# A change to a kernel

A Trainium2 kernel in raw Bass. Each change is traced through the code before it is run; then its result is given, and at the end why.

## The inputs

From the reference program:

~~~python
D_MODEL = 1024
BATCH = 1
SEQ = 256
DEPTH = 1
DEC_BATCH = 8
DEC_SEQ = 8
PAST_LEN = 2048
PAGE_SIZE = 128
SSD_INNER = 2 * D_MODEL
SSD_HEAD_DIM = 64
SSD_HEADS = SSD_INNER // SSD_HEAD_DIM
SSD_STATE = 128
SSD_GROUPS = 4
SSD_HPG = SSD_HEADS // SSD_GROUPS
CONV_K = 4
CONV_DIM = SSD_INNER + 2 * SSD_GROUPS * SSD_STATE
SSD_CHUNK = 128
GLA_HEADS = 4
GLA_KEY_DIM = D_MODEL // 2
GLA_VAL_DIM = D_MODEL
GLA_DK = GLA_KEY_DIM // GLA_HEADS
GLA_DV = GLA_VAL_DIM // GLA_HEADS
GLA_GATE_RANK = 16
GLA_TAU = 16.0
GLA_CHUNK = 64
N_EXPERTS = 16
N_EXPERT_GROUPS = 4
EXPERTS_PER_GROUP = N_EXPERTS // N_EXPERT_GROUPS
TOP_K = 2
EXPERT_FF = D_MODEL // 2
EPS = 1e-6
IN_SIZES = (SSD_INNER, CONV_DIM, SSD_HEADS, GLA_KEY_DIM, GLA_KEY_DIM, GLA_VAL_DIM, GLA_VAL_DIM,
            GLA_GATE_RANK, D_MODEL, D_MODEL)
IN_DIM = sum(IN_SIZES)
IN_OFFSETS = tuple(int(o) for o in np.cumsum(IN_SIZES)[:-1])
kernel_name = "hybrid_ssd_gla_moe_adaln_step"
~~~

The reference program's inputs, by name, type and shape:

~~~text
x_prompt: float32 [1, 256, 1024]
x_sample: float32 [8, 8, 1024]
c_prompt: float32 [1, 1024]
c_sample: float32 [8, 1024]
state_conv: float32 [1, 8, 3, 3072]
state_ssm: float32 [1, 8, 32, 64, 128]
state_gla: float32 [1, 8, 4, 128, 256]
w_ada: float32 [1, 1024, 6144]
b_ada: float32 [1, 6144]
norm1_w: float32 [1, 1024]
w_in: float32 [1, 1024, 10288]
conv_w: float32 [1, 4, 3072]
conv_b: float32 [1, 3072]
dt_bias: float32 [1, 32]
a_log: float32 [1, 32]
d_skip: float32 [1, 32]
ssd_norm_w: float32 [1, 2048]
w_ssd_br: float32 [1, 2048, 1024]
gla_gate_up: float32 [1, 16, 512]
gla_gate_b: float32 [1, 512]
gla_norm_w: float32 [1, 256]
w_gla_br: float32 [1, 1024, 1024]
merge_b: float32 [1, 2048]
w_out: float32 [1, 1024, 1024]
norm2_w: float32 [1, 1024]
w_router: float32 [1024, 16]
router_bias: float32 [16]
w_exp_gate: float32 [1, 16, 1024, 512]
w_exp_up: float32 [1, 16, 1024, 512]
w_exp_down: float32 [1, 16, 512, 1024]
final_norm_w: float32 [1024]
~~~

## The kernel

This version passes the check below. Parts that the changes do not touch are left out, as marked.

~~~python
from contextlib import ExitStack
import numpy as np
import concourse.bass as bass
from concourse import mybir
ALU = mybir.AluOpType
ACT = mybir.ActivationFunctionType
AX = mybir.AxisListType
F32 = mybir.dt.float32
U8 = mybir.dt.uint8
P = 128
D = 1024
KT = D // P
NP_, NS, ST = 256, 8, 8
NSAMP = NS * ST
T = NP_ + NSAMP
NSEQ = 1 + NS
QUAD = 32
# ... lines 18 to 32 left out
TAU = 16.0
# ... lines 34 to 47 left out
C_QS = C_EPS + 1
C_ID = C_QS + NSEQ
# ... lines 50 to 65 left out
def weight_order():
# ... lines 67 to 71 left out
    for i, c in enumerate(p2):
# ... lines 73 to 91 left out
N_CHUNK = len(ORDER)
F_SLOT = [5, 9, 14, 18]
N2 = 32
ROUTER_OS = 26
ROUTER_LOGITS = 2
# ... lines 97 to 104 stand in the diff
WIDE = BLOCKS * P
LEAD = R - 2
def build(nc, d):
    ctx = ExitStack()
    with ctx:
        def sb(name, shape, dt=F32):
            return ctx.enter_context(nc.sbuf_tensor(name, shape, dt))
# ... lines 112 to 118 left out
        hFw = sb("hF", [P, KT * T + 2 * ST])
        hF = hFw[:, 0:KT * T].rearrange("p (k t) -> p k t", t=T)
# ... lines 121 to 133 left out
        mod = sb("mod", [P, 48, NSEQ])
        modA = sb("modA", [P, KT, NSEQ])
        cF = sb("cF", [P, KT, NSEQ])
        scF = sb("scF", [P, KT, QUAD])
        rst = sb("rst", [P, T])
        cvs = sb("cvs", [P, NCONV, NS * 3])
# ... lines 140 to 146 left out
        G_SIZE = 9900
        G = sb("G", [P, G_SIZE])
# ... lines 149 to 153 left out
            def take(self, *dims, part=P):
                n = int(np.prod(dims))
                a = self.region[0:part, self.at:self.at + n]
                self.at += n
                assert self.at <= self.width, (self.at, self.width)
                if len(dims) == 2:
                    a = a.rearrange("p (a b) -> p a b", a=dims[0])
                if len(dims) == 3:
                    a = a.rearrange("p (a b c) -> p a b c", a=dims[0], b=dims[1])
                return a
# ... lines 164 to 183 left out
        tmpx.at = 14 * T
# ... lines 185 to 187 left out
        sn = ssd.take(2, NS, P)
        so = ssd.take(2, NS, P)
# ... lines 190 to 202 left out
        EB = prc.take(NS, HEADS)
        dtm = prc.take(NS, HEADS)
# ... lines 205 to 207 left out
        moe = Carve(G, G_SIZE)
        gbF = moe.take(KT, T)
        rs4 = moe.take(GROUPS, T)
        late = Carve(G, 6656)
        xT = late.take(3, D)
        gT = late.take(2, D)
        wT = late.take(D)
        gsx = late.take(KT, NSAMP)
        moe.at = late.width
        ssq = moe.take(3)
        spare = moe.take(1)
        combF = moe.take(3 * P)
        cpsS = moe.take(NSEQ)
# ... lines 221 to 228 stand in the diff
        pair = moe.take(3 * EG, 6)
        gsc = moe.take(3, EG)
        geq = moe.take(3, EG)
        gone = moe.take(3, EG)
        mx = moe.take(3, 1)
        mx2 = moe.take(3, 1)
        mb = moe.take(3, E)
        eq = moe.take(3, E)
        o12 = moe.take(6, E)
        o1, o2 = o12[:, 0:3], o12[:, 3:6]
        os_ = moe.take(4, E)
        pos = moe.take(3, 3 * E)
        comb = pos[:, 2]
        picks = moe.take(3, 3 * E)
        sel = moe.take(TOP, 9)
        cnt = moe.take(E)
        cin = moe.take(E)
        mf = moe.take(E + 1)
        meta = sb("meta", [P, E + 1], mybir.dt.int32)
        idx = sb("idx", [P, TOP, 6], mybir.dt.uint32)
        wr = sb("wr", [P, KT, QUAD])
        rb = sb("rb", [P, E])
        combB = xsF
        hT = regA[:, 2560:5632].rearrange("p (a c) -> p a c", a=3)
# ... lines 253 to 257 left out
        hF_ = hF[:, :, :].rearrange("p k t -> p (k t)")
        yE = hF_[:, 0:2 * 2 * WIDE].rearrange("p (v c) -> p v c", v=2)
        actT = hF_[:, 4 * WIDE:5 * WIDE].rearrange("p (k c) -> p k c", k=BLOCKS)
        xs01 = hF_[:, 0:2 * D].rearrange("p (a c) -> p a c", a=2)
# ... lines 262 to 275 left out
        pj = [ps("pjA"), ps("pjB")]
# ... lines 277 to 279 left out
        ident = cst[:, C_ID:C_ID + P]
        upper = cst[:, C_U:C_U + P]
        after = cst[:, C_R:C_R + P]
# ... lines 283 to 295 left out
        quads = cst[:, C_QS:C_QS + NSEQ]
        quads_e = cst[:, C_QE:C_QE + E]
        TT = [(0, P, P), (P, 2 * P, P), (NP_, T, NSAMP)]
# ... lines 299 to 315 left out
        s_rst = sem("s_rst")
# ... lines 317 to 321 left out
        s_mod = sem("s_mod")
# ... lines 323 to 400 left out
        s_rqc = sem("s_rqc")
        s_rtp = sem("s_rtp")
        s_rta = sem("s_rta")
# ... lines 404 to 415 left out
        s_ht = sem("s_ht")
        s_htc = sem("s_htc")
# ... lines 418 to 502 left out
        def _(sp):
# ... lines 504 to 622 left out
            with sp.If(few(sp)):
# ... lines 624 to 626 left out
                sp.dma_start(hT, d["xd"][2 * P:XROWS, :].rearrange("(a p) c -> p a c", p=P)).then_inc(s_xe[1], 16)
# ... lines 628 to 653 left out
            for t, (c0, c1, rows) in enumerate(TT):
                sp.wait_ge(s_f, t + 1)
                sp.dma_start(d["y"][c0:c1, :], hT[0:rows, t, :]).then_inc(s_out, 16)
# ... lines 657 to 663 left out
        def _(pe):
# ... lines 665 to 676 left out
            def ada(i, out):
                w = chunk(i)
                for k in range(KT):
                    q = k % 4 * QUAD
                    mm = pe.matmul(out[q:q + QUAD, 0:256], scF[:, k, :], w[:, k, :], start=(k < 4), stop=(k >= 4),
                                   tile_position=(0, q), skip_group_check=True)
# ... lines 683 to 685 left out
            def ada_turn(c, out):
                pe.wait_ge(s_adc, c + 1)
                for half in range(2):
                    mm = pe.matmul(out[:, half * NSEQ:(half + 1) * NSEQ],
                                      (adaS[:, c % 2, :] if c >= 8 else ada0[:, c % 4, :])[:, half * P:half * P + P],
                                   quads, start=True, stop=True)
# ... lines 692 to 711 left out
            for k in range(KT):
                q = k % 4 * QUAD
                mm = pe.matmul(b[1][q:q + QUAD, 0:T], wgl[:, k, :], hF[:, k, :], start=(k < 4), stop=(k >= 4),
                               tile_position=(0, q), skip_group_check=True)
# ... lines 716 to 736 left out
            def level(j):
# ... lines 738 to 747 left out
                left, right = (kF[:, hd, :], qF[:, hd, :]) if lv == 0 else (buf, buf)
                if size == 256:
                    pe.matmul(bank[:, 0:P], left[:, 0:P], right[:, P:2 * P], start=True, stop=True).then_inc(s_gp, 1)
# ... lines 751 to 763 left out
            def gla_read(hd):
# ... lines 765 to 767 left out
                for c in range(4):
                    mm = pe.matmul(b[4][QUAD * c:QUAD * c + QUAD, :], qg[:, 2 * ST * c:2 * ST * c + QUAD],
                                   sgi[:, 2 * c:2 * c + 2, :].rearrange("p a c -> p (a c)"), start=True, stop=True,
                                   tile_position=(0, QUAD * c))
# ... lines 772 to 793 left out
            def gla_state(hd, r):
# ... lines 795 to 798 left out
                for i in range(2):
                    rows = slice(QUAD * i, QUAD * i + QUAD)
                    mm = pe.matmul(b[2 + i], kds[rows, :], vm[rows, r, :], start=True, stop=True,
                                   tile_position=(QUAD * i, 0))
# ... lines 803 to 839 left out
            def b_turn(t):
# ... lines 841 to 845 left out
                for g in range(GROUPS):
# ... lines 847 to 849 left out
                    for c0, win in windows(bcFw, g):
                        mm = pe.matmul(b[0][c0:c0 + QUAD, g * P:g * P + P], win, ident, start=True, stop=True,
                                       tile_position=(0, c0))
                mm.then_inc(s_btr, 1)
            def cb(g):
# ... lines 855 to 859 left out
                for c0, win in windows(bcFw, g):
                    pe.matmul(b[3][c0:c0 + QUAD, NP_:T], win, bcF[:, 4 + g, NP_:T], start=True, stop=True,
                              tile_position=(0, c0))
# ... lines 863 to 866 left out
            for s in range(N2):
# ... lines 868 to 873 left out
                if s % 2:
                    pe.wait_ge(s_mod, 1 + s // 2)
# ... lines 876 to 912 left out
            def x_turn(q):
# ... lines 914 to 921 left out
                for c0, win in windows(xsFw, q):
                    mm = pe.matmul(b[0][c0:c0 + QUAD, 2 * P:3 * P], win, ident, start=True, stop=True,
                                   tile_position=(0, c0))
# ... lines 925 to 941 left out
            for q in range(PAIRS):
# ... lines 943 to 964 left out
                for j in range(2):
                    pe.matmul(b[4][:, NP_:T], yS[:, q % 2, j, :], pick[:, j, :], start=False, stop=True,
                              skip_group_check=True)
# ... lines 968 to 971 left out
                else:
                    pe.wait_ge(s_cbc, 3)
                    pe.wait_ge(s_mod, 17)
                for c in range(4):
                    rows = slice(QUAD * c, QUAD * c + QUAD)
                    mm = pe.matmul(upd[c][:, 0:2 * P], bT[rows, 2, g * P:g * P + P],
                                   xd[rows, 3:5, :].rearrange("p a c -> p (a c)"), start=True, stop=True,
                                   tile_position=(QUAD * c, 0))
# ... lines 980 to 1008 left out
            pe.wait_ge(s_mod, 17)
            for k in range(KT):
                q = k % 4 * QUAD
                mm = pe.matmul(b[0][q:q + QUAD, 0:NSEQ], wr[:, k, :], mod[:, 24 + k, :], start=(k < 4), stop=(k >= 4),
                               tile_position=(0, q), skip_group_check=True)
# ... lines 1014 to 1024 left out
            def square_sum(t):
                pe.wait_ge(s_sq, t + 1)
                mm = pe.matmul(b[0][:, 0:T], ones, rs4[:, 2 + t % 2, :], start=(t == 0), stop=(t == KT - 1),
                               skip_group_check=True)
                mm.then_inc(s_nss, 1)
            def router(ks):
                for k in ks:
                    pe.wait_ge(s_hk, 2 * k + 2)
                    q = k % 4 * QUAD
# ... lines 1034 to 1061 stand in the diff
                for half in range(2):
                    t = 2 * c + half
                    if c:
                        pe.wait_ge(s_mxv, 24 + 3 * (t - 2) + 2)
                    tile(w, half, gbF, 0, True, True)
# ... lines 1067 to 1074 left out
            router((4, 5, 6))
            square_sum(7)
            router((7,)).then_inc(s_rtq, 1)
            turn_u(0)
            pe.wait_ge(s_nsd, 2)
# ... lines 1080 to 1103 stand in the diff
            pe.matmul(ranks, upper, flat_os, start=True, stop=True)
            for t in range(1, 4):
                mm = pe.matmul(ranks[:, t * E:], ones, flat_os[:, 0:(4 - t) * E], start=False, stop=True,
                               skip_group_check=True)
            mm.then_inc(s_rank, 1)
            pe.wait_ge(s_htc, 6)
            pe.wait_ge(s_gsx, 1)
            for n in range(12):
                if n >= 4:
                    pe.wait_ge(s_tmc, n - 3)
                bank = (b[4], b[5], pj[0], pj[1])[n % 4]
                for k in range(4):
                    f = 4 * (n % 2) + k
                    if n < 6:
                        c0, c1, rows = TT[n // 2]
                        mm = pe.transpose(bank[0:rows, k * P:k * P + P], x2[:, f, c0:c1], ident)
                    elif n < 10:
                        col = vec[:, V_FIN + f:V_FIN + f + 1] if n < 8 else mod[:, 40 + f, 0:1]
                        mm = pe.matmul(bank[:, k * P:k * P + P], col.to_broadcast([P, P]), ident, start=True, stop=True)
                    else:
                        mm = pe.transpose(bank[0:NSAMP, k * P:k * P + P], gsx[:, f, :], ident)
                mm.then_inc(s_tm, 1)
            def turn_tokens(t):
                pe.wait_ge(s_xe[0] if t == 0 else s_xe[1], 16 if t == 0 else 32)
                if t:
                    pe.wait_ge(s_htc, 6 + t)
                    pe.wait_ge(s_hev, t)
                src = xs01[:, t, :] if t < 2 else hT[:, t - 2, :]
                for k in range(KT):
                    mm = pe.transpose(b[k // 4][:, (k % 4) * P:(k % 4 + 1) * P], src[:, k * P:(k + 1) * P], ident)
                mm.then_inc(s_xt2, 1)
            def tiled(bank, rows, w, first, last):
                for c in range(BLOCKS):
                    pe.matmul(bank[CAP:P, c * P:(c + 1) * P], rows(c, True), w[:, WIDE:512],
                              start=first and c == 0, stop=last, tile_position=(0, CAP), skip_group_check=True)
# ... lines 1139 to 1168 left out
            with pe.If(few(pe)):
                pe.wait_ge(s_tmc, 12)
                turn_tokens(0)
                pe.wait_ge(s_htc, 7)
# ... lines 1173 to 1253 left out
        def seqs(a):
            return a[:, NP_:T].rearrange("p (s t) -> p s t", t=ST)
        @block.scalar
        def _(act):
# ... lines 1258 to 1263 left out
            act.activation(scF[:, :, 0:NSEQ], cF[:, :, :], ACT.Silu).then_inc(s_silc, 1)
            def root(n):
                act.wait_ge(s_nss, n)
                act.activation(rst[:, :], b[0][:, 0:T], ACT.Sqrt, bias=eps, scale=1.0 / D).then_inc(s_nsd, 1)
            def ada_copy(c, src):
# ... lines 1269 to 1272 left out
                act.activation(dst[:, c % depth, :], src[:, 0:256], ACT.Copy).then_inc(s_adc, 1)
# ... lines 1274 to 1278 left out
            act.wait_ge(s_rst, 2)
            for k in range(KT // 2):
                act.activation(hF[:, k, 0:NP_], oF[:, k, 0:NP_], ACT.Identity, bias=mod[:, k, 0:1],
                               scale=modA[:, k, 0:1]).then_inc(s_mp, 1)
# ... lines 1283 to 1289 left out
            act.activation(glr[:, :], b[1][:, 0:T], ACT.Copy).then_inc(s_glrc, 1)
            def evac(g):
                tile_done(act, g)
                src = pj[g % 2][:, 0:T]
                if g < 4:
                    act.activation(qF[:, g, :], src, ACT.Copy, scale=float(GDK) ** -0.5).then_inc(s_ev, 1)
                elif g < 8:
                    act.activation(kF[:, g - 4, :], src, ACT.Copy).then_inc(s_ev, 1)
                elif g < 16:
                    if g >= 10:
                        act.wait_ge(s_vtr, g - 9)
                    act.activation(vst[:, g % 2, :], src, ACT.Copy).then_inc(s_ev, 1)
                elif g < 24:
                    act.activation(rF[:, g - 16, :], src, ACT.Copy).then_inc(s_ev, 1)
                elif g < 48:
# ... lines 1305 to 1310 left out
                    act.activation(row[:, S0:EXTW].rearrange("p (s t) -> p s t", t=SW)[:, :, 3:SW], seqs(src),
                                   ACT.Copy).then_inc(s_ev, 1)
                elif g < 64:
# ... lines 1314 to 1318 left out
                    act.activation(zF[:, g - 48, :], src, ACT.Copy).then_inc(s_ev, 1)
                elif g < 72:
                    if g == 64:
                        act.wait_ge(s_og, 1)
                    act.activation(rF[:, g - 64, :], src, ACT.Copy).then_inc(s_ev, 1)
# ... lines 1324 to 1331 left out
            act.activation(gax, gax, ACT.Exp, scale=-1.0).then_inc(s_gxa, 1)
# ... lines 1333 to 1338 left out
            for s in range(N2):
                for j in (2 * s, 2 * s + 1):
                    if j < NL * GH and j % NL:
                        hd, lv, size, n = level_of(j)
                        act.wait_ge(s_ge, 8 * hd + lv)
                        act.activation(ebuf[:, j % 2, 0:n], ebuf[:, j % 2, 0:n], ACT.Exp,
                                       scale=1.0 / TAU).then_inc(s_gexp, 1)
                if s in F_SLOT:
                    hd = F_SLOT.index(s)
                    act.wait_ge(s_kde, hd + 1)
                    act.activation(ekd, ekd, ACT.Exp, scale=1.0 / TAU).then_inc(s_kdx, 1)
# ... lines 1350 to 1352 left out
                    act.activation(eg, gF[:, hd, NP_:T], ACT.Exp, scale=1.0 / TAU).then_inc(s_kdx, 1)
                evac(16 + s)
                if s - 1 in F_SLOT:
# ... lines 1356 to 1359 left out
                    act.activation(oS, b[4][:, :].rearrange("p (a c) -> p a c", a=2), ACT.Copy).then_inc(s_ys, 1)
                if s % 2:
                    ada_copy(8 + s // 2, b[5])
                for hd in range(GH):
                    if s == F_SLOT[hd] + 2:
                        act.wait_ge(s_o, hd + 1)
                        for v in range(2):
                            act.activation(oF[:, 2 * hd + v, :], b[2 + v][:, 0:T], ACT.Copy).then_inc(s_oc, 1)
# ... lines 1368 to 1370 left out
                        act.activation(gfin, b[4][:, 0:GDV], ACT.Copy).then_inc(s_gpfc, 1)
# ... lines 1372 to 1376 left out
                if s == 21:
# ... lines 1378 to 1380 left out
                    act.activation(dta, dta, ACT.Exp, scale=-1.0).then_inc(s_dta, 1)
                    act.wait_ge(s_dta, 3)
                    act.activation(dta, dta, ACT.Ln, bias=1.0).then_inc(s_dta, 1)
                if s == 23:
# ... lines 1385 to 1391 left out
                    act.activation(csF[0:HEADS, :], b[2][0:HEADS, 0:T], ACT.Copy).then_inc(s_csa, 1)
# ... lines 1393 to 1399 left out
                if 25 <= s < 28:
                    t = s - 25
                    act.wait_ge(s_btr, t + 1)
                    act.activation(bT[:, t, :], b[0][:, :], ACT.Copy).then_inc(s_btc, 1)
# ... lines 1404 to 1420 left out
            for q in range(PAIRS):
# ... lines 1422 to 1429 left out
                for j in range(2):
                    cols = slice(64 * j, 64 * j + 64)
                    act.activation(yS[:, q % 2, :, cols], b[1][:, 0:2 * P].rearrange("p (a c) -> p a c", a=2)[:, :, cols],
                                   ACT.Copy, scale=ecs[:, 2 * q + j:2 * q + j + 1]).then_inc(s_ys, 1)
# ... lines 1434 to 1436 left out
                act.activation(fin2[:, q % 2, :], b[0][:, 3 * P:4 * P], ACT.Copy).then_inc(s_pfc, 1)
# ... lines 1438 to 1453 left out
                    act.wait_ge(s_ysm, t + 1)
                    act.activation(zF[:, 4 * t:4 * t + 4, :], xsF[:, 4 * t:4 * t + 4, :], ACT.Square).then_inc(s_ysq, 1)
            act.wait_ge(s_ynv, 4)
            act.activation(rs4, rs4, ACT.Sqrt).then_inc(s_ysd, 1)
# ... lines 1458 to 1463 stand in the diff
                if t >= 2:
                    act.wait_ge(s_nss, t)
                act.activation(rs4[:, 2 + t % 2, :], x2[:, t, :], ACT.Square).then_inc(s_sq, 1)
            act.wait_ge(s_nss, 1 + KT)
            act.activation(rst[:, :], b[0][:, 0:T], ACT.Sqrt, bias=eps, scale=1.0 / D).then_inc(s_nsd, 1)
# ... lines 1469 to 1483 stand in the diff
                rows = TT[t][2] if n < 6 else NSAMP if n >= 10 else P
                dst = xT[:, t] if n < 6 else wT if n < 8 else gT[:, t - 4]
                act.activation(dst[0:rows, half * 512:half * 512 + 512], (b[4], b[5], pj[0], pj[1])[n % 4][0:rows, :],
                               ACT.Copy).then_inc(s_tmc, 1)
            with act.If(few(act)):
                def copy_tokens(t):
                    act.wait_ge(s_xt2, t + 1)
                    act.activation(heS[:, 0:4, t * P:(t + 1) * P], b[0][:, :].rearrange("p (k c) -> p k c", k=4),
                                   ACT.Copy).then_inc(s_htc, 1)
                def rows_of(e, v, back):
                    at = act.value_load(meta[0:1, e + 1:e + 2] if isinstance(e, int) else meta[0:1, bass.ds(e + 1, 1)],
# ... lines 1495 to 1497 left out
                    act.activation(heF[:, v], rows_at(at), ACT.Copy).then_inc(s_hea, 1)
                copy_tokens(0)
                def one(e, v):
                    if isinstance(e, int) and e == 0:
# ... lines 1502 to 1504 left out
                        act.wait_ge(s_htc, 8)
# ... lines 1506 to 1509 left out
                        act.wait_ge(s_htc, 6 + XROWS // P)
# ... lines 1511 to 1518 left out
                def y_half(e, v, back):
# ... lines 1520 to 1522 left out
                    act.activation(yE[:, v].rearrange("p (b c) -> p b c", b=BLOCKS)[:, :, 0:P],
                                   pj[0][:, 0:WIDE].rearrange("p (b c) -> p b c", b=BLOCKS), ACT.Copy).then_inc(s_eya, 1)
                experts(act, one)
                y_half(E - 1, (E - 1) % 2, 0)
                for t, (c0, c1, rows) in enumerate(TT):
                    act.wait_ge(s_y12[t], 32)
                    act.activation(hT[0:rows, t, :], hT[0:rows, t, :], ACT.Copy,
                                   scale=sel[0:rows, 0, 6 + t:7 + t]).then_inc(s_w1, 1)
            with act.Else():
                act.wait_ge(s_xd, 16 * 6)
                act.wait_ge(s_ctr, 1)
                act.activation(combF[0:E, 0:T], b[2][0:E, 0:T], ACT.Copy).then_inc(s_ctc, 1)
                for e in range(E):
                    act.wait_ge(s_cbb, e + 1)
                    act.activation(combB[:, e, :], b[4 + e % 2][:, 0:T], ACT.Copy).then_inc(s_cbx, 1)
# ... lines 1538 to 1544 left out
                for n in range(6):
# ... lines 1546 to 1548 left out
                    act.activation(hT[0:rows, t, half * 512:half * 512 + 512], b[n % 2][0:rows, :],
                                   ACT.Copy).then_inc(s_ytc, 1)
            for t, (c0, c1, rows) in enumerate(TT):
# ... lines 1552 to 1555 left out
                act.activation(ssq[0:rows, t:t + 1], ssq[0:rows, t:t + 1], ACT.Sqrt, bias=eps[0:rows, :],
                               scale=1.0 / D).then_inc(s_fsd, 1)
        @block.gpsimd
        def _(pool):
            def modulate(n, src, shift):
# ... lines 1561 to 1563 left out
                pool.wait_ge(s_rst, n + 1)
# ... lines 1565 to 1578 left out
            for s in range(N2 + 1):
# ... lines 1580 to 1592 left out
                if s in F_SLOT:
# ... lines 1594 to 1600 left out
                    pool.tensor_tensor(qg[:, 0:NSAMP], qF[:, hd, NP_:T], eg, ALU.mult).then_inc(s_kdm, 1)
# ... lines 1602 to 1616 left out
                if s == 22:
                    pool.wait_ge(s_dtv, 4)
                    pool.tensor_tensor(dtm, dta[:, 2:3, :].to_broadcast([P, NS, HEADS]),
                                       seqs_m.unsqueeze(2).to_broadcast([P, NS, HEADS]), ALU.mult).then_inc(s_dtm, 1)
            for q in range(PAIRS):
                if q == 0:
# ... lines 1623 to 1631 left out
                    pool.tensor_tensor(wm, wdec[:, 3:4, :].to_broadcast([P, 2, HEADS]),
                                       half_m.unsqueeze(2).to_broadcast([P, 2, HEADS]), ALU.mult).then_inc(s_dtm, 1)
# ... lines 1634 to 1636 left out
                hs = slice(2 * q, 2 * q + 2)
# ... lines 1638 to 1642 left out
                pool.tensor_tensor(byhead(o_[:, 0:2]), byhead(x_[:, 0:2]),
                                   wdec[:, 0:2, hs].unsqueeze(3).to_broadcast([P, 2, 2, HD]), ALU.mult).then_inc(s_xdd, 1)
                pool.tensor_tensor(byhead(o_[:, 2:3]), byhead(x_[:, 0:1]),
                                   wdec[:, 2:3, hs].unsqueeze(3).to_broadcast([P, 1, 2, HD]), ALU.mult).then_inc(s_xdd, 1)
                pool.tensor_tensor(byhead(o_[:, 3:5]), byhead(x_[:, 2:3]).to_broadcast([P, 2, 2, HD]),
                                   wm[:, :, hs].unsqueeze(3).to_broadcast([P, 2, 2, HD]), ALU.mult).then_inc(s_xdd, 1)
# ... lines 1649 to 1651 left out
                pool.tensor_tensor(byhead(so[:, q % 2]), byhead(sn[:, q % 2]),
                                   EB[:, :, hs].unsqueeze(3).to_broadcast([P, NS, 2, HD]), ALU.mult).then_inc(s_sm, 1)
                if q == 1:
                    pool.wait_ge(s_onv, 13)
                    pool.wait_ge(s_sil, 1)
# ... lines 1657 to 1663 stand in the diff
                                            in_=hT[0:rows, t, :], in_offset=None).then_inc(s_xd, 16)
            with pool.If(few(pool)):
                pool.wait_ge(s_dsp, DISPATCH_STEPS)
                for v in range(2):
                    pool.wait_ge(s_yd[v], 32 * (E // 2))
                pool.wait_ge(s_xd, 16 * 6)
                for t, (c0, c1, rows) in enumerate(TT):
                    for j, dst in enumerate((hT, y2)):
# ... lines 1672 to 1682 left out
            for t, (c0, c1, rows) in enumerate(TT):
                pool.wait_ge(s_gm, t + 1)
                pool.tensor_tensor(hT[0:rows, t, :], hT[0:rows, t, :], xT[0:rows, t, :], ALU.add).then_inc(s_x3, 1)
        def masked_cb(dve, g):
            dve.wait_ge(s_cb, g + 1)
            o_ = cbm[:, g % 2, :]
            dve.tensor_tensor(o_[:, 0:NP_].rearrange("p (a c) -> p a c", a=2), b[3][:, 0:NP_].rearrange("p (a c) -> p a c", a=2),
                              upper.unsqueeze(1).to_broadcast([P, 2, P]), ALU.mult).then_inc(s_cbc, 1)
# ... lines 1691 to 1693 left out
        def _(dve):
            nv = Chain(dve, s_nv)
            st = Chain(dve, s_set)
            dve.memset(qg[:, NSAMP:], 0.0)
# ... lines 1698 to 1704 left out
            def norm(n, done):
                dve.wait_ge(s_nsd, n)
                dve.reciprocal(rst[:, :], rst[:, :]).then_inc(s_rst, 1)
                dve.wait_ge(s_rst, done)
# ... lines 1709 to 1719 left out
            dve.tensor_tensor(oF[:, :, :], oF[:, :, :], rst[:, :].unsqueeze(1).to_broadcast([P, KT, T]),
                              ALU.mult).then_inc(s_rst, 1)
            dve.wait_ge(s_ld0, 16)
            dve.wait_ge(s_adt, 8)
            dve.tensor_tensor(mod[:, 0:16, :], b[5][:, 0:16 * NSEQ].rearrange("p (a b) -> p a b", b=NSEQ),
                              vec[:, 0:16].unsqueeze(2).to_broadcast([P, 16, NSEQ]), ALU.add).then_inc(s_mod, 1)
            dve.wait_ge(s_mod, 1)
            scales(8, V_N1)
            dve.wait_ge(s_rst, 2)
# ... lines 1729 to 1742 left out
            for v in range(8):
# ... lines 1744 to 1746 left out
                dve.tensor_copy(vT[0:NSAMP, 2, v * P:v * P + P], b[4][0:NSAMP, 2 * P:3 * P]).then_inc(s_vcp, 1)
# ... lines 1748 to 1818 left out
            for s in range(N2 + 1):
# ... lines 1820 to 1838 left out
                for hd in range(GH):
                    if s == F_SLOT[hd] + 1:
# ... lines 1841 to 1845 left out
                        dve.tensor_copy(kds[0:NSAMP, :], b[4][0:NSAMP, 2 * P:3 * P]).then_inc(s_kdc, 1)
# ... lines 1847 to 1852 left out
                if s == 21:
                    dve.wait_ge(s_dtp, 1)
                    dve.tensor_tensor(dtx[:, 0:2, :], b[0][:, 0:64].rearrange("p (a b) -> p a b", a=2),
                                      dtb[:, :].unsqueeze(1).to_broadcast([P, 2, HEADS]), ALU.add).then_inc(s_dtv, 1)
# ... lines 1857 to 1890 left out
                if s and s % 2 == 0:
                    c = 7 + s // 2
                    dve.wait_ge(s_adt, c + 1)
                    dve.tensor_tensor(mod[:, 2 * c:2 * c + 2, :], b[5][:, 256:256 + 2 * NSEQ].rearrange("p (a b) -> p a b", b=NSEQ),
                                      vec[:, 2 * c:2 * c + 2].unsqueeze(2).to_broadcast([P, 2, NSEQ]),
                                      ALU.add).then_inc(s_mod, 1)
            def scaled(q):
# ... lines 1898 to 1902 left out
                dve.tensor_tensor(xdt[:, q % 2].rearrange("p a (h c) -> p a h c", h=2),
                                  b[0][:, 0:3 * P].rearrange("p (a h c) -> p a h c", a=3, h=2),
                                  dtx[:, :, hs].unsqueeze(3).to_broadcast([P, 3, 2, HD]), ALU.mult).then_inc(s_xdt, 1)
# ... lines 1906 to 1950 left out
            for g in range(GROUPS):
                dve.wait_ge(s_sil, 2 + g)
                y_ = xsF[:, 4 * g:4 * g + 4, :]
                dve.tensor_tensor(y_, y_, zF[:, 4 * g:4 * g + 4, :], ALU.mult).then_inc(s_ysm, 1)
# ... lines 1955 to 1969 left out
            for t in range(8):
# ... lines 1971 to 1980 left out
                if t in (5, 6, 7):
                    if t == 5:
                        yn.wait()
                    for u in ((0, 1, 2, 3, 4, 5), (6, 7, 8, 9, 10), (11, 12, 13, 14, 15))[t - 5]:
                        y_ = xsF[:, u, :]
# ... lines 1986 to 1994 left out
            dve.wait_ge(s_mod, 17)
            scales(32, V_N2)
            dve.tensor_copy(gsx.rearrange("p k (s t) -> p k s t", t=ST),
                            mod[:, 40:48, 1:].unsqueeze(3).to_broadcast([P, KT, NS, ST])).then_inc(s_gsx, 1)
            dve.memset(os_, 0.0)
            dve.memset(xsFw[:, NX * T:NX * T + CAP], 0.0)
            dve.memset(r3, 1.0)
            dve.memset(combF[:, T:], 0.0)
            dve.memset(cpsx[:, NSAMP:], 0.0)
            dve.wait_ge(s_rtq, 1)
            dve.tensor_copy(cpsS, b[0][:, 0:NSEQ])
            st(dve.tensor_copy(cpsx[:, 0:NSAMP].rearrange("p (s t) -> p s t", t=ST),
                               b[0][:, 1:NSEQ].unsqueeze(2).to_broadcast([P, NS, ST])))
            def residual(src, base, t, chain, tmp):
                x_ = x2[:, t, :]
                chain(dve.scalar_tensor_tensor(x_[:, 0:NP_], src[:, 0:NP_], mod[:, base + t, 0:1], x_[:, 0:NP_],
                                               ALU.mult, ALU.add))
                chain(dve.tensor_tensor(seqs(tmp), seqs(src), mod[:, base + t, 1:].unsqueeze(2).to_broadcast([P, NS, ST]),
                                        ALU.mult))
                chain.wait()
                chain(dve.tensor_tensor(seqs(x_), seqs(x_), seqs(tmp), ALU.add))
            for t in range(8):
                dve.wait_ge(s_used if t % 2 else s_first, C_OUT + t // 2 + 1)
                residual(pj[t % 2], 16, t, mv, rs4[:, t % 2, :])
                dve.tensor_scalar(hF[:, t, 0:NP_], x2[:, t, 0:NP_], modA[:, t, 0:1], None, ALU.mult).then_inc(s_hk, 1)
                mv.wait()
                dve.tensor_tensor(seqs(hF[:, t, :]), seqs(x2[:, t, :]), modA[:, t, 1:].unsqueeze(2).to_broadcast([P, NS, ST]),
                                  ALU.mult).then_inc(s_hk, 1)
                if t == 5:
                    dve.wait_ge(s_rtp, 1)
                    dve.tensor_copy(cT[:, 0:2, :], b[2][:, 0:E].unsqueeze(1).to_broadcast([P, 2, E]))
                    st(dve.tensor_copy(cT[:, 2, :], b[2][:, E:2 * E]))
# ... lines 2027 to 2035 stand in the diff
            rt = Chain(dve, s_rtv)
            def step(ins):
                rt(ins)
                rt.wait()
            def first_largest(out, val, w, prio, tmp):
                step(dve.tensor_reduce(mx, val, AX.X, ALU.max))
                step(dve.tensor_tensor(tmp, val, mx.to_broadcast([P, 3, w]), ALU.is_equal))
                step(dve.tensor_tensor(tmp, tmp, prio.unsqueeze(1).to_broadcast([P, 3, w]), ALU.mult))
                step(dve.tensor_reduce(mx2, tmp, AX.X, ALU.max))
# ... lines 2045 to 2051 stand in the diff
            step(dve.tensor_tensor(lg, lg, cT, ALU.add))
            assert rt.n == ROUTER_LOGITS, rt.n
            bie = flat(bi).rearrange("p (a b) -> p a b", a=3)
            dve.wait_ge(s_rta, 1)
            st.wait()
            step(dve.tensor_tensor(bie, scr, rb[:, :].unsqueeze(1).to_broadcast([P, 3, E]), ALU.add))
# ... lines 2058 to 2060 left out
            step(dve.tensor_reduce(flat(gsc).unsqueeze(2), pair, AX.X, ALU.max))
# ... lines 2062 to 2064 left out
            step(dve.tensor_tensor(mb4, bi, flat(gone).unsqueeze(2).to_broadcast([P, 12, EPG]), ALU.add))
# ... lines 2066 to 2069 left out
            step(dve.tensor_tensor(os_[0:NSAMP, 2], o1[0:NSAMP, 2], o2[0:NSAMP, 2], ALU.add))
# ... lines 2071 to 2084 left out
            dstep(dve.scalar_tensor_tensor(mf[:, 0:E], cin, -1.0, cnt, ALU.add, ALU.subtract))
            dstep(dve.tensor_tensor(pos[:, 0].rearrange("p (a b) -> p a b", a=3), ranks,
                                    mf[:, 0:E].unsqueeze(1).to_broadcast([P, 3, E]), ALU.add))
            o12_ = flat(o12).rearrange("p (j r) -> p j r", j=2)
            dstep(dve.tensor_tensor(picks[:, 0:2], o12_, pos[:, 0:1].to_broadcast([P, 2, 3 * E]), ALU.mult))
# ... lines 2090 to 2095 stand in the diff
            dstep(dve.tensor_reduce(mf[:, E:E + 1], cnt, AX.X, ALU.max))
            dstep(dve.tensor_copy(meta[:, :], mf))
            assert ds_.n == DISPATCH_META, ds_.n
            for j, o_ in enumerate((o1, o2)):
                dstep(dve.tensor_tensor(picks[:, 1:3], pos[:, 1:3], flat(o_).unsqueeze(1).to_broadcast([P, 2, 3 * E]), ALU.mult))
                dstep(dve.tensor_reduce(sel[:, j, 3:9].unsqueeze(2),
# ... lines 2102 to 2105 left out
            def gated(t, rows):
                if cm.n:
                    cm.wait()
                y_ = hT[0:rows, t, :]
                dve.tensor_tensor(y_, y_, gT[0:rows, t // 2, :], ALU.mult).then_inc(s_gm, 1)
            with dve.If(few(dve)):
# ... lines 2112 to 2116 left out
                def y_half(e, v, back):
# ... lines 2118 to 2120 left out
                    dve.tensor_copy(yE[:, v].rearrange("p (b c) -> p b c", b=BLOCKS)[:, :, P:2 * P],
                                    pj[1][:, 0:WIDE].rearrange("p (b c) -> p b c", b=BLOCKS)).then_inc(s_eyv, 1)
# ... lines 2123 to 2141 left out
                turned(E - 1, 0)
                y_half(E - 1, (E - 1) % 2, 0)
                for t, (c0, c1, rows) in enumerate(TT):
                    dve.wait_ge(s_w1, t + 1)
                    cm(dve.scalar_tensor_tensor(hT[0:rows, t, :], y2[0:rows, t, :], sel[0:rows, 1, 6 + t:7 + t],
# ... lines 2147 to 2155 stand in the diff
                for k in range(KT):
                    hm(dve.tensor_scalar(hF[:, k, 0:NP_], hF[:, k, 0:NP_], mod[:, 24 + k, 0:1], None, ALU.add))
                h_ = hF[:, :, NP_:T].rearrange("p k (s t) -> p k s t", t=ST)
                hm(dve.tensor_tensor(h_, h_, mod[:, 24:32, 1:].unsqueeze(3).to_broadcast([P, KT, NS, ST]), ALU.add))
                dve.wait_ge(s_tm, 12)
# ... lines 2161 to 2170 left out
                def add_down(e, back):
                    for c in range(2):
                        for t in range(4):
                            down_done(dve, e, c, t, back)
                            row = yacc[:, 2 * t + c, :]
                            if isinstance(e, int) and e == back:
                                dve.tensor_copy(row, pj[t % 2][:, 0:T]).then_inc(s_ya, 1)
                            else:
                                if c == 0 and t == 0:
                                    dve.wait_ge(s_ya, 8 * e - 8 * back)
                                dve.tensor_tensor(row, row, pj[t % 2][:, 0:T], ALU.add).then_inc(s_ya, 1)
# ... lines 2182 to 2184 left out
                for t, (c0, c1, rows) in enumerate(TT):
                    dve.wait_ge(s_ytc, 2 * t + 2)
                    gated(t, rows)
            for t, (c0, c1, rows) in enumerate(TT):
# ... lines 2189 to 2191 left out
                y_ = hT[0:rows, t, :]
                dve.scalar_tensor_tensor(y_, y_, ssq[0:rows, t:t + 1], wT[0:rows, :], ALU.mult, ALU.mult).then_inc(s_f, 1)
def constants():
# ... lines 2195 to 2209 left out
    own = once[:, None] & (tok[:, None] // ST == tok[None, :] // ST)
# ... lines 2211 to 2290 left out
    for k, shape in outs.items():
# ... lines 2292 to 2305 left out
~~~

## The check

Each version is built for the chip and then run in the instruction-level simulator with its race detector on. The run must end, and the outputs must be finite and agree with the reference within bounds. A version can fail by a data race, a semaphore race, a deadlock, NaN or inf, wrong values, a read of memory that it has not written, or a refusal by the build. The simulator fills memory that was never written with NaN and refuses most reads of bytes that still belong to an earlier tile.

## Change 1, to the kernel above

~~~diff
--- before.py
+++ after.py
@@ -97,8 +97,7 @@
 DISPATCH_IDX = 7
 DISPATCH_META = 11
 DISPATCH_STEPS = 16
-SHIFT_QUAD = [0, 1, 2, 3, 1, 2]
-TURNS = [(0, 0), (1, 0), (2, 0), (0, 1), (1, 1), (2, 1)]
+TURNS = [(0, 0), (0, 1), (1, 0), (1, 1), (2, 0), (2, 1)]
 assert N_CHUNK - C_MOE == 6 * E and R == 6 and XROWS % P == 0
 AHEAD = 3
 BLOCKS = CAP // QUAD
@@ -221,8 +220,7 @@
         cpsx = moe.take(P)
         cT = moe.take(3, E)
         lg = moe.take(3, E)
-        shR = moe.take(D)
-        s9 = moe.take(NSAMP)
+        shX = moe.take(KT, NSAMP)
         r3 = moe.take(3)
         scr = moe.take(3, E)
         bi = moe.take(3 * EG, EPG)
@@ -1034,28 +1032,21 @@
                     mm = pe.matmul(b[1][q:q + QUAD, 0:T], wr[:, k, :], hF[:, k, :], start=(k < 4), stop=(k >= 4),
                                    tile_position=(0, q), skip_group_check=True)
                 return mm
-            turn_bank = [b[3], pj[0], pj[1], b[4], b[5], b[0]]
+            turn_bank = [b[3], b[0], pj[0], pj[1], b[4], b[5]]
             def turn_u(n):
                 t, half = TURNS[n]
                 c0, c1, rows = TT[t]
                 for k in range(4):
-                    pe.matmul(turn_bank[n][0:rows, k * P:k * P + P], hF[:, 4 * half + k, c0:c1], ident,
-                              start=(k == 0), stop=False, skip_group_check=True)
+                    mm = pe.transpose(turn_bank[n][0:rows, k * P:k * P + P], hF[:, 4 * half + k, c0:c1], ident)
+                mm.then_inc(s_ht, 1)
             def shift_rows():
-                flat_mod = mod[:, :, :].rearrange("p a q -> p (a q)")
                 for k in range(KT):
-                    at = (24 + k) * NSEQ
-                    for q in range(4):
-                        mm = pe.matmul(b[4 + k // 4][QUAD * q:QUAD * q + QUAD, k % 4 * P:k % 4 * P + P],
-                                       flat_mod[:, at:at + QUAD], ident, start=True, stop=True, tile_position=(0, QUAD * q))
+                    mm = pe.matmul(pj[k // 4][0:NSAMP, k % 4 * P:k % 4 * P + P], shX[:, k, :], ident, start=True, stop=True)
                 mm.then_inc(s_ht, 1)
-            def turn_shift(n):
-                t, half = TURNS[n]
-                c0, c1, rows = TT[t]
-                q = SHIFT_QUAD[n] * QUAD
-                left = s9[q:q + NSEQ, :] if t == 2 else rst[q:q + 1, c0:c1]
-                pe.matmul(turn_bank[n][0:rows, :], left, shR[q:q + left.shape[0], 512 * half:512 * half + 512],
-                          start=False, stop=True, tile_position=(q, 0), skip_group_check=True).then_inc(s_ht, 1)
+                for k in range(KT):
+                    mm = pe.matmul(b[4 + k // 4][:, k % 4 * P:k % 4 * P + P], mod[:, 24 + k, 0:1].to_broadcast([P, P]), ident,
+                                   start=True, stop=True)
+                mm.then_inc(s_ht, 1)
             pe.wait_ge(s_mxv, 24)
             for c in range(4):
                 w = chunk(C_OUT + c)
@@ -1080,24 +1071,17 @@
             for t, (c0, c1, rows) in enumerate(TT):
                 mm = pe.matmul(b[0][0:rows, t:t + 1], rst[:, c0:c1], ident[:, 0:1], start=True, stop=True)
             mm.then_inc(s_rtp, 1)
-            pe.wait_ge(s_rqc, 1)
+            pe.wait_ge(s_rqc, 2)
             pe.wait_ge(s_set, 9 + 1)
             for t in range(3):
                 mm = pe.matmul(b[2][:, t * E:(t + 1) * E], combF[:, t * P:(t + 1) * P], quads_e, start=True, stop=True)
             mm.then_inc(s_rtp, 1)
             shift_rows()
+            pe.wait_ge(s_rst, 4)
             turn_u(1)
-            turn_u(2)
-            pe.wait_ge(s_rta, 3)
-            turn_u(3)
-            turn_u(4)
-            pe.wait_ge(s_rst, 3)
-            for n in range(4):
-                turn_shift(n)
-            pe.wait_ge(s_rst, 5)
-            turn_u(5)
-            turn_shift(4)
-            turn_shift(5)
+            for n, copied in ((2, 2), (3, 3), (4, 5), (5, 7)):
+                pe.wait_ge(s_rta, copied)
+                turn_u(n)
             pe.wait_ge(s_rtv, ROUTER_OS)
             ranks = b[1][:, 64:64 + 4 * E]
             flat_os = os_.rearrange("p a b -> p (a b)")
@@ -1458,6 +1442,9 @@
             for t in range(8):
                 act.activation(rF[:, t, :], rF[:, t, :], ACT.Sigmoid,
                                bias=vec[:, V_MRG + t:V_MRG + 1 + t]).then_inc(s_sil, 1)
+            act.wait_ge(s_mod, 17)
+            act.activation(shX.rearrange("p k (s t) -> p k s t", t=ST),
+                           mod[:, 24:32, 1:].unsqueeze(3).to_broadcast([P, KT, NS, ST]), ACT.Copy).then_inc(s_rqc, 1)
             act.activation(spare, eps, ACT.Sqrt)
             for t in range(KT):
                 act.wait_ge(s_mxv, 24 + 3 * t + 3)
@@ -1469,15 +1456,11 @@
             act.activation(spare, eps, ACT.Sigmoid)
             act.wait_ge(s_rtv, ROUTER_LOGITS)
             act.activation(scr, lg, ACT.Sigmoid).then_inc(s_rta, 1)
-            act.wait_ge(s_ht, 1)
-            for half in range(2):
-                act.activation(shR[:, 512 * half:512 * half + 512], b[4 + half][:, :], ACT.Copy).then_inc(s_rta, 1)
-            act.wait_ge(s_rst, 5)
-            for n, (t, half) in enumerate(TURNS):
+            for t, half in ((2, 0), (2, 1), (0, 0), (1, 0), (0, 1), (1, 1)):
                 rows = TT[t][2]
-                act.wait_ge(s_ht, n + 2)
-                act.activation(hT[0:rows, t, half * 512:half * 512 + 512], (b[3], pj[0], pj[1], b[4], b[5], b[0])[n][0:rows, :],
-                               ACT.Copy, scale=r3[0:rows, t:t + 1]).then_inc(s_htc, 1)
+                act.wait_ge(s_ht, 3 if t < 2 else 2)
+                act.activation(hT[0:rows, t, half * 512:half * 512 + 512], (pj if t == 2 else b[4:6])[half][0:rows, :],
+                               ACT.Copy).then_inc(s_rta, 1)
             for n in range(12):
                 t, half = divmod(n, 2)
                 act.wait_ge(s_tm, n + 1)
@@ -1657,7 +1640,7 @@
                     pool.tensor_tensor(oF[:, :, :], oF[:, :, :], rF[:, :, :], ALU.mult).then_inc(s_og, 1)
             pool.wait_ge(s_dsp, DISPATCH_IDX)
             for t, (c0, c1, rows) in enumerate(TT):
-                pool.wait_ge(s_htc, 4 + t)
+                pool.wait_ge(s_htc, 2 * t + 2)
                 for j in range(TOP):
                     pool.indirect_dma_start(out=d["xd"][:, :],
                                             out_offset=bass.IndirectOffsetOnAxis(ap=idx[0:rows, j, t:t + 1], axis=0),
@@ -2027,9 +2010,6 @@
             dve.wait_ge(s_rtq, 2)
             dve.tensor_copy(combF[:, 0:T], b[1][:, 0:T]).then_inc(s_rqc, 1)
             dve.wait_ge(s_nsd, 2)
-            own = slice(2 * QUAD, 2 * QUAD + NSEQ)
-            dve.tensor_tensor(s9[own, :].rearrange("p (s t) -> p s t", t=ST), seqs(rst[own, :]),
-                              quads[own, 1:].unsqueeze(2).to_broadcast([NSEQ, NS, ST]), ALU.mult).then_inc(s_rst, 1)
             dve.wait_ge(s_rtp, 2)
             dve.reciprocal(r3[:, 0:2], b[0][:, 0:2]).then_inc(s_rst, 1)
             dve.reciprocal(r3[0:NSAMP, 2:3], b[0][0:NSAMP, 2:3]).then_inc(s_rst, 1)
@@ -2045,7 +2025,7 @@
                 step(dve.tensor_tensor(out, tmp, mx2.to_broadcast([P, 3, w]), ALU.is_equal))
             def flat(a):
                 return a.rearrange("p a b -> p (a b)")
-            dve.wait_ge(s_rst, 5)
+            dve.wait_ge(s_rst, 4)
             dve.wait_ge(s_rtp, 3)
             step(dve.tensor_tensor(lg, b[2][:, 0:3 * E].rearrange("p (a b) -> p a b", a=3),
                                    r3.unsqueeze(2).to_broadcast([P, 3, E]), ALU.mult))
@@ -2090,6 +2070,13 @@
             dstep(dve.tensor_reduce(sel[:, :, 0:3], picks[:, 0:2].rearrange("p a (b c) -> p a b c", b=3), AX.X, ALU.add))
             dstep(dve.tensor_copy(idx[:, :, 0:3], sel[:, :, 0:3]))
             assert ds_.n == DISPATCH_IDX, ds_.n
+            dve.wait_ge(s_rta, 7)
+            for n, (t, half) in enumerate(TURNS):
+                rows = TT[t][2]
+                dve.wait_ge(s_ht, 3 + n if n else 1)
+                y_ = hT[0:rows, t, half * 512:half * 512 + 512]
+                dve.scalar_tensor_tensor(y_, (b[3], b[0], pj[0], pj[1], b[4], b[5])[n][0:rows, :], r3[0:rows, t:t + 1], y_,
+                                         ALU.mult, ALU.add).then_inc(s_htc, 1)
             dstep(dve.tensor_tensor(pos[:, 1].rearrange("p (a b) -> p a b", a=3), ranks,
                                     yrow.unsqueeze(1).to_broadcast([P, 3, E]), ALU.add))
             dstep(dve.tensor_scalar(mf[:, 0:E], mf[:, 0:E], 1.0, None, ALU.add))
@@ -2147,9 +2134,9 @@
                                                 hT[0:rows, t, :], ALU.mult, ALU.add))
                     gated(t, rows)
             with dve.Else():
-                dve.wait_ge(s_ht, 7)
+                dve.wait_ge(s_ht, 8)
                 dve.reciprocal(rst[:, :], rst[:, :]).then_inc(s_rst, 1)
-                dve.wait_ge(s_rst, 6)
+                dve.wait_ge(s_rst, 5)
                 hm = Chain(dve, s_hk, 2 * KT)
                 hm(dve.tensor_tensor(hF[:, :, :], hF[:, :, :], rst[:, :].unsqueeze(1).to_broadcast([P, KT, T]), ALU.mult))
                 hm.wait()
~~~

### Trace

1. The diff, in order.
   - TURNS is reordered to (0,0),(0,1),(1,0),(1,1),(2,0),(2,1) and SHIFT_QUAD goes.
   - In `moe`, `shR` (1024) and `s9` (64) become `shX` (8×64 = 512). Later fields slide down by 576 floats.
   - PE: `turn_bank` is b3,b0,pj0,pj1,b4,b5, `turn_u` becomes closed transposes with an `s_ht` increment, `shift_rows` fills pj and b4/b5, and `turn_shift` is gone.
   - PE waits: `s_rqc` 2, `s_rst` 4, then `s_rta` 2,3,5,7.
   - ACT: writes `shX` (increments `s_rqc`), then makes six copies into `hT` on `s_rta`.
   - Pool: `s_htc` wait becomes 2t+2.
   - DVE: the `s9` write is removed, `s_rst` wait is 4, six `scalar_tensor_tensor` into `hT` increment `s_htc`, and the Else waits become `s_ht` 8 and `s_rst` 5.

2. `s_ht` counts. `turn_u(0)` gives 1. `shift_rows` gives 2 after the pj matmuls and 3 after the b4/b5 matmuls. `turn_u(1..5)` give 4,5,6,7,8. DVE waits `3 + n if n else 1`: 1,4,5,6,7,8, one per turn. ACT waits 2 for t=2 (pj) and 3 for t<2 (b4/b5). Else waits 8, the total. All come from PE, whose matmuls complete in program order.

3. `s_rta` counts. The sigmoid gives 1. Copies (2,0),(2,1),(0,0),(1,0),(0,1),(1,1) give 2..7. pj0 is last read at 2, pj1 at 3, b4 at 5, b5 at 7. PE waits (2,2),(3,3),(4,5),(5,7) for exactly those banks. DVE's `s_rta` 7 covers every `hT` byte before it is read.

4. `s_rst` counts. The first norm ends at 2. The two `r3` reciprocals give 3 and 4, since the `s9` increment left. DVE waits 4, PE waits 4, and Else adds one to reach 5.

5. Could `turn_u(1)` write b0 while it is read? b0 held the square sum (ACT read, PE waits `s_nsd` 2), the `cpsS`/`cpsx` source (DVE) and the three columns for `r3`. The `r3` reads are the later DVE ones, and `pe.wait_ge(s_rst, 4)` precedes the transpose.

6. Could `shift_rows` hit pj while the residuals read it? The last residual reads pj1 at t=7. DVE then copies b1 into `combF` with `s_rqc`. PE now needs 2, the `combF` copy plus ACT's `shX`. With only two printed increments, 2 needs both in either order. Could another wait at 1 be met by the wrong engine's increment? The printed code has one wait on `s_rqc`, now 2. The old b4/b5 write sat behind the same DVE copy.

7. Who initialises `shX`? ACT writes all of `[P, KT, NS, ST]` from `mod[:, 24:32, 1:]` after `s_mod` 17. The count is 1 plus 16 for c=8..23, so 17 is the last. The layout k, s·8+t matches `shX[:, k, :]` as 64 output rows. Input and output have a partition dim plus three, the form `gsx` has on DVE. Copy is in every activation set, so it forces no missing function.

8. Place of `shX`. From 6656: 3+1+384+9+128+48+48 puts it at 7277..7789. `late` ends at 6656, so no later tile there overlaps. Earlier users of G (the SSD carve with `sn`, `so`) have offsets that are left out. ACT writes `shX` after its pair loop, after `s_ynv` 4 and the eight merge sigmoids. DVE work behind `s_ynv` comes after its pair work. Whether an outgoing state DMA could still be reading those bytes is decided in left-out lines. The same holds for `os_`, whose memset moves from 8770 to 8194. Neither can be settled here; no printed line shows an overlap.

9. Space: the fields shrink by 576 floats, so `take`'s assertion has more room.

10. Values. Matmul is lhsT.T @ rhs. With `shX` as lhsT and `ident`, row m col n is `shX[n, k, m]`, the shift of the token's own sample. With `mod[:, 24 + k, 0:1].to_broadcast`, every row holds the prompt's shift; the same construction serves `mod[:, 40 + f, 0:1]`. DVE then forms turned u × `r3` + shift. The old path formed (u + shift·rst)·r3 with `r3` = 1/rst. Both give the same result. For t=2 only 64 rows are touched, and `r3[0:NSAMP, 2:3]` is written for them.

11. Accumulation bits. Each new output block is written once with start, or by a transpose, at disjoint columns. A start clears bits of the whole bank but no data, and none of these blocks is added to later, so nothing is lost. Four 128-column fp32 blocks are exactly 2 KiB.

12. DVE operand rules. The new instruction has one PSUM tensor (fp32), one SBUF tensor and a `[rows,1]` SBUF scalar, output to SBUF. The Trainium skill's PSUM page allows at most one tensor input from PSUM, which holds. In-place `y_` has equal input and output addresses, and all SBUF operands start at partition 0.

13. Does a cycle of waits form? PE's `shift_rows` needs `s_rqc` 2 and `s_set` 10, both from work not behind the new waits, except ACT's `s_mod` 17, which DVE's earlier adds into `mod` meet. ACT's sigmoid needs `s_rtv` 2, which needs `s_rtp` 3, issued before `shift_rows`. ACT's copies need `s_ht` 2 and 3, then PE finishes turns 2..5 and issues `ranks` after `s_rtv` 26. DVE reaches its `s_rta` 7 only after the ranks, with every `s_ht` increment independent of that. No cycle.

14. `s_htc` changes owner to DVE. Pool waits 2,4,6, and TURNS completes t=0 at 2, t=1 at 4, t=2 at 6. Could ACT's `copy_tokens` increments mix with these? They need `s_xt2`, which PE posts after `s_tmc` 12, itself behind `pe.wait_ge(s_htc, 6)`. That wait also protects b4, b5 and pj from the `x2` turns, since DVE's reads are done at 6.

15. Removed waits: ACT's `s_rst` 5 guarded `r3`, which ACT no longer reads. PE's `s_rst` 3 guarded `s9`, gone. In Else, `rst` is rewritten after PE's reads (`s_rtp` 2) and `hF` after `s_ht` 8. Is `hT` written too early in `regA`? The first copy follows `s_ht` 2, behind the whole output projection on PE and DVE's residuals; sp's lines near there are left out.

16. Weighing: every printed count matches and the arithmetic is equivalent. The riskiest new access is ACT's early write of `shX` into G, whose earlier occupants are only partly printed. Its use is closed by `pe.wait_ge(s_rqc, 2)`. If something breaks, it would be a race there. The forecast is a pass.

Verdict before the run: it passes the check (chance of passing: 80 in 100).

### Result

The version passed the check.

## Why change 1 passed

A near version failed with a data race:

~~~text
PsumBankConflict: PSUM bank conflict (core 0): Activation READ(pjA) and the earlier PE WRITE(pjA) both use PSUM bank 0, partitions 0-31, and nothing orders them: the earlier instruction is PE instruction #1919 and engine Activation is only synchronized with PE instructions through #1915.
Prior Instruction I-3388 :  PE Matmult out=[dt.float32@pjA_set+384:[[512, 64], [1, 128]]] in=[dt.float32@cst_set+138:[[1356, 128], [1, 128]], dt.float32@G_set+7469:[[9900, 128], [1, 64]]] start_tensor_calc=True stop_tensor_calc=True tile_size=(128, 64) tile_position=(0, 0) 
[cut]
~~~

From that version to this one:

~~~diff
--- before.py
+++ after.py
@@ -1459,5 +1459,5 @@
             for t, half in ((2, 0), (2, 1), (0, 0), (1, 0), (0, 1), (1, 1)):
                 rows = TT[t][2]
-                act.wait_ge(s_ht, 2 if t < 2 else 1)
+                act.wait_ge(s_ht, 3 if t < 2 else 2)
                 act.activation(hT[0:rows, t, half * 512:half * 512 + 512], (pj if t == 2 else b[4:6])[half][0:rows, :],
                                ACT.Copy).then_inc(s_rta, 1)
@@ -2074,5 +2074,5 @@
             for n, (t, half) in enumerate(TURNS):
                 rows = TT[t][2]
-                dve.wait_ge(s_ht, 3 + n)
+                dve.wait_ge(s_ht, 3 + n if n else 1)
                 y_ = hT[0:rows, t, half * 512:half * 512 + 512]
                 dve.scalar_tensor_tensor(y_, (b[3], b[0], pj[0], pj[1], b[4], b[5])[n][0:rows, :], r3[0:rows, t:t + 1], y_,
~~~

The easiest place to break was the count on `s_ht`, which `turn_u(0)` increments before `shift_rows()` is issued. By the printed code, `turn_u(0)` gives 1, the pj matmuls give 2, the b4/b5 matmuls give 3, and the later turns give 4 to 8. ACT must see 2 before it reads pj and 3 before it reads b4/b5. `act.wait_ge(s_ht, 3 if t < 2 else 2)` asks exactly that.

The near version waited for 1 and 2. The 1 was already met by `turn_u(0)`. Its message names an Activation read of pjA against PE instruction #1919, I-3388, whose output is pjA+384 and whose operand is G+7469. That is the k=3 matmul of `shX` (7277 + 3·64). ACT was ordered only through #1915, likely via `s_rtp` and `s_rtv`, with the four pj0 matmuls after it. So the message's rule, two engines on one bank and partitions with nothing ordering them, decided that case. The PSUM skill page gives the same rule per bank and quadrant.

The DVE line `3 + n if n else 1` changes only n=0, from 3 to 1. The value 1 is exactly the completion of b3, and `s_rta` 7 already implies that shift rows are done.

After ACT's reads, the `s_rta` waits 2, 3, 5, 7 free pj0, pj1, b4 and b5 for reuse.

The trace in hindsight. The forecast was right. Step 2 decided it, with step 3 for bank reuse: its values 1, 2, 3 and 4 to 8 recount correctly. Step 8's start 7277 is confirmed by the message's 7469.



Step 16 ranks the early `shX` write as riskiest but closes it with `pe.wait_ge(s_rqc, 2)`, which orders only PE's later read, not G's earlier occupants. The near run shows the `s_ht` offset was a live risk. Steps 8 and 15 rested on left-out lines. The pass settles for the simulator that no race was found there on G or `hT`; the chip was not run.

To carry over. When a producer gains increments on a semaphore it already raised for an earlier step, recount every consumer's threshold from the first increment, and match each value to the bank that consumer reads.
